# A change to a kernel

A Trainium2 kernel in raw Bass. Each change is traced through the code before it is run; then its result is given, and at the end why.

## The inputs

From the reference program:

~~~python
D_MODEL = 1024
BATCH = 1
SEQ = 256
DEPTH = 2
N_MEM = 256
D_MIX = D_MODEL
CONV_HEADS = 4
CONV_DIM = D_MIX // 4
CONV_WIDTH = 3
REC_HEADS = 4
REC_DIM = D_MIX // 2
REC_HEAD_DIM = REC_DIM // REC_HEADS
REC_EXPAND = 128
REC_FDIM = REC_HEADS * REC_EXPAND
CHUNK = 64
POOL_DIM = D_MIX - CONV_DIM - REC_DIM
POOL_WINDOWS = (2, 4, 8, 16)
POOL_GROUP = POOL_DIM // len(POOL_WINDOWS)
D_IN = 3 * CONV_DIM + 2 * REC_FDIM + 2 * REC_DIM + POOL_DIM
CA_HEADS = 4
CA_HEAD_DIM = D_MODEL // CA_HEADS
D_FF = 2816
ALPHA = (2.0 * DEPTH) ** 0.25
BETA = (8.0 * DEPTH) ** -0.25
LN_EPS = 1e-5
RMS_EPS = 1e-6
GRID_W = 64
CTX_LEN = 256
N_MIXERS = 2
N_HEADS = 8
N_KV_HEADS = 2
HEAD_DIM = D_MODEL // N_HEADS
KV_REP = N_HEADS // N_KV_HEADS
QKV_DIM = (N_HEADS + 2 * N_KV_HEADS) * HEAD_DIM
Q_BLOCK = 128
WINDOW = 128
ROPE_THETA = 10000.0
NEG_INF = -1e30
N_WINDOW_LAYERS = DEPTH // N_MIXERS
PEER_HEADS = 8
PEER_TOPK = 16
N_KEYS = 128
N_EXPERTS = N_KEYS * N_KEYS
PEER_QDIM = 256
def setup_inputs(seed=0):
    out = dict(first_inputs(seed))
    for name, value in second_inputs(seed + 1).items():
        if name != "x":
            out[name + "_2"] = value
    return out
def setup_inputs(seed=0):
    import zlib
    import numpy as np
    out = dict(_drawn_inputs(seed))
    spreads = {}
    factors = {'rec_norm_g': 8.0,
     'pool_scale': 7.025,
     'norm1_gain_2': 8.0,
     'norm2_gain_2': 4.326,
     'q_norm_gain_2': 8.0,
     'k_norm_gain_2': 8.0,
     'attn_sinks_2': 8.0}
    for name, (base, spread) in spreads.items():
        noise = np.random.default_rng([zlib.crc32(name.encode()), seed]).standard_normal(out[name].shape)
        drawn = base * np.exp(spread * noise) if base else spread * noise
        out[name] = __import__('jax').numpy.asarray(drawn.astype(out[name].dtype))
    for name, factor in factors.items():
        out[name] = (out[name] * factor).astype(out[name].dtype)
    return out
~~~

## The kernel

This version passes the check below. Parts that the changes do not touch are left out, as marked.

~~~python
from contextlib import ExitStack, contextmanager
import numpy as np
import concourse.bass as bass
from concourse import mybir
F32 = mybir.dt.float32
BF16 = mybir.dt.bfloat16
U32 = mybir.dt.uint32
U8 = mybir.dt.uint8
ALU = mybir.AluOpType
ACT = mybir.ActivationFunctionType
AX = mybir.AxisListType.X
P = 128
D = 1024
KT = D // P
T = 256
NB = T // P
L = 2
# ... lines 18 to 36 left out
WR = 4
MIX_CHUNKS = 64
ADA_CHUNKS, QKV_CHUNKS, WO_CHUNKS, PQ_CHUNKS = 48, 12, 8, 16
# ... lines 40 to 42 left out
FIRST_ADA = 12
ROW_TILES = ADA_CHUNKS - FIRST_ADA
SECOND_CHUNKS = QKV_CHUNKS + WO_CHUNKS + PQ_CHUNKS
PQ_AT = QKV_CHUNKS + WO_CHUNKS
LAYER_1 = FIRST_ADA + SECOND_CHUNKS
# ... lines 48 to 53 left out
ROW_LOADS = (FIRST_ADA - WR + QKV_CHUNKS + WO_CHUNKS + 2 * PQ_CHUNKS) // WR + CTX_MOD_ROWS + 1
# ... lines 55 to 64 left out
QUERY_PARTS = (0, 2), (2, 4), (4, 8), (8, 12), (12, 16)
QUERY_BANKS = 0, 1, 0, 1, 0
SCORE_AT = 0, 512, 0, 1024, 1536
LAST_PART = len(QUERY_PARTS) - 1
AHEAD_CHUNKS = QUERY_PARTS[LAST_PART][0]
# ... lines 70 to 94 left out
CONSTS = dict(ident=128, mean_d=128, rot=128, cos=256, sin=256, rcount=512, restart=256,
# ... lines 96 to 99 left out
    at, out = 0, {}
# ... lines 101 to 104 left out
AHEAD = dict(chunk_done=WR, gate_done=2, up_done=2, down_done=2, row_used=GR, h_done=1, z_done=1, hidden_done=1)
class Lane:
    def __init__(self, eng, refills=()):
        self.eng, self.refills, self.loops, self.count = eng, refills, [], {}
    def begin(self, name):
        return 0 if name in self.refills else AHEAD.get(name, 0)
    def now(self, sem, back=0):
        v = self.count.setdefault(sem.name, self.begin(sem.name)) - back
        for reg, per in self.loops:
            if per.get(sem.name):
                v = reg * per[sem.name] + v
        return v
    def skip(self, sem, by):
        self.count[sem.name] = self.count.get(sem.name, self.begin(sem.name)) + by
# ... lines 119 to 121 left out
    def adds(self, sem, by=1):
        self.skip(sem, by)
        return by
# ... lines 125 to 135 left out
def program(nc, a, out):
    with ExitStack() as ctx:
        def sems(names):
            return [ctx.enter_context(nc.semaphore(n)) for n in names.split()]
# ... lines 140 to 144 left out
        (silu_done, hidden_done, resid_done, resid_pairs, mean_done, centred_done, square_done, square_pairs, var_done,
         std_done, scaled_done, h_done) = sems(
            "silu_done hidden_done resid_done resid_pairs mean_done centred_done square_done square_pairs var_done "
            "std_done scaled_done h_done")
# ... lines 149 to 160 left out
        (sq2_done, ms2_done, std2_done, norm2_done, mod2_done) = sems(
            "sq2_done ms2_done std2_done norm2_done mod2_done")
# ... lines 163 to 172 left out
        (mod_row_taken, mod_tm_in, row_step, row_summed) = sems("mod_row_taken mod_tm_in row_step row_summed")
# ... lines 174 to 186 left out
        def sb(name, cols, dt=F32):
            return ctx.enter_context(nc.sbuf_tensor(name, [P, cols], dt))
# ... lines 189 to 195 left out
        x_t = view(sb("x_t", KT * T), 0, KT, T)
# ... lines 197 to 215 left out
        first = sb("first", L * n_first)
# ... lines 217 to 242 left out
        ident, mean_d, rot = const("ident"), const("mean_d"), const("rot")
        cos, sin, restart, iota = const("cos"), const("sin"), const("restart"), const("iota")
        rcount = const("rcount", 2, T)
        ALL, FIRST_BLOCK, LAST_BLOCK = slice(0, T), slice(0, P), slice(P, T)
# ... lines 247 to 274 left out
        sq2 = view(arena, 0, KT, T)
# ... lines 276 to 304 left out
        top_iu = arena[:, 12544:12800].bitcast(U32).rearrange("p (j k) -> p j k", k=TOPK)
        cand2 = view(arena, 12800, PEER_H, TOPK * TOPK)
        onehot = [arena[:, at:at + D].bitcast(BF16).rearrange("p (h k a) -> p h k a", k=TOPK, a=TOPK)
                  for at in (8192, 12800)]
        pscore2 = view(arena, 14848, 2 * PEER_H, N_KEYS)
        products = [view(arena, 16896 + D * i, D) for i in range(2)]
        ada_row = [view(arena, at, 512) for at in (16896, 18532)]
        mod_row = view(arena, 6144, 512)
        row_acc = view(arena, 6656, 512)
        mod_tm = view(mem_tile, 6 * T, P)
        mod_rows = nc.dram_tensor("mod_rows", (2, ADA_CHUNKS * P), F32, kind="Internal").ap()
        ps_a = ctx.enter_context(nc.psum_tensor("ps_a", [P, 2048], F32))
        ps_b = ctx.enter_context(nc.psum_tensor("ps_b", [P, 1024], F32))
        ps_c = ctx.enter_context(nc.psum_tensor("ps_c", [P, 512], F32))
        ps_d = ctx.enter_context(nc.psum_tensor("ps_d", [P, 512], F32))
        acc_t = view(ps_a, 0, KT, T)
        def query_place(l, i):
            return (l * N_PAIRS + 1 + i) % PAIRS
        block = ctx.enter_context(nc.Block())
        @block.sync
# ... lines 325 to 331 stand in the diff
                turns = n // WR
                per = {f"weights_{s}": 16 for s in range(WR)}
                if turns > 2:
                    with sp.loop(turns, chunk_done=WR, **per) as i:
                        for s in range(WR):
# ... lines 337 to 343 stand in the diff
                    fw[:, ft % 2, part, :],
                    a["ffn"][bass.ds(tile, 1), part, :, :].rearrange("a p c -> (a p) c")).then_inc(
                    ff_in[part][ft % 2], sp.adds(ff_in[part][ft % 2], 16))
            chunk_loads(a["second_w"], 0, WR)
            for s in range(WR):
                eng.dma_start(rows[:, GR - WR + s, :], a["second_w"][WR + s]).then_inc(early_in[s], 16)
            eng.dma_start(consts[:, :], a["consts"]).then_inc(consts_in, 16)
            eng.dma_start(ctx_t, a["ctx_t"]).then_inc(ctx_in, 16)
            chunk_loads(a["second_w"], 2 * WR, FIRST_ADA - 2 * WR)
            eng.dma_start(first[:, :], a["vecs1"]).then_inc(first_in, 16)
            eng.dma_start(subk, a["subk"]).then_inc(subk_in, 16)
            def mod_row_loads(i):
                chunk_loads(a["second_w"], LAYER_1 + WR * ROW_AT[i], WR)
            chunk_loads(a["second_w"], FIRST_ADA, QKV_CHUNKS)
            mod_row_loads(0)
            chunk_loads(a["second_w"], FIRST_ADA + QKV_CHUNKS, WO_CHUNKS)
            mod_row_loads(1)
            chunk_loads(a["second_w"], FIRST_ADA + PQ_AT, PQ_CHUNKS)
            eng.dma_start(masks_u32[:, :], a["masks"]).then_inc(x_mem_masks_in, 16)
            eng.dma_start(x_t, a["x_t"]).then_inc(x_mem_masks_in, 16)
            eng.dma_start(mem_t, a["mem_t"]).then_inc(x_mem_masks_in, 16)
            chunk_loads(a["second_w"], FIRST_ADA + PQ_AT, PQ_CHUNKS)
# ... lines 366 to 369 left out
            for l in range(L):
                mix_at, row_at = l * MIX_CHUNKS, CTX_MOD_ROWS + 4 * l
                for w in range(2):
# ... lines 373 to 376 left out
                        mod_row_loads(row_at)
                    else:
                        chunk_loads(a["mix_w"], mix_at + (MIX_CHUNKS - WR), WR)
                        mod_row_loads(row_at + 1)
                        mod_row_loads(row_at + 2)
                    with sp.loop(FT_TURNS, **ff_turn) as i:
                        for ft in range(FT_STEP):
                            for part in range(3):
                                ff_loads(i * FT_STEP + (l * (2 * FT) + (w * FT + 2 + ft)), ft, part)
                    if w == 0:
                        chunk_loads(a["mix_w"], mix_at, MIX_CHUNKS - WR)
                    else:
                        mod_row_loads(row_at + 3)
            def query_loads(l, at, i0, i1):
                for i in range(i0, i1):
                    eng.dma_start(pairs[:, query_place(l, i), :, :],
                                  a["second_w"][at + PQ_AT + 2 * i:at + PQ_AT + 2 * i + 2].rearrange(
                                      "a p c -> p a c")).then_inc(query_in[i], 16)
            mod_row_loads(MOD_ROWS - 2)
            chunk_loads(a["second_w"], FIRST_ADA, 2 * WR)
# ... lines 397 to 404 stand in the diff
                eng.wait_ge(out_done, 16 * MOD_ROWS // 2)
            eng.dma_start(mod_tm[0:2 * ADA_CHUNKS, :], mod_rows.rearrange("c (j t) -> (c j) t", t=P)).then_inc(
                mod_tm_in, 16)
            chunk_loads(a["second_w"], FIRST_ADA + QKV_CHUNKS + WR, WO_CHUNKS - WR)
            chunk_loads(a["second_w"], FIRST_ADA + PQ_AT + AHEAD_CHUNKS, PQ_CHUNKS - AHEAD_CHUNKS)
            chunk_loads(a["second_w"], FIRST_ADA + QKV_CHUNKS, WO_CHUNKS + PQ_CHUNKS)
            chunk_loads(a["second_w"], LAYER_1 + ADA_CHUNKS, 4)
            eng.wait_ge(chunk_done, sp.now(chunk_done))
            eng.dma_start(window, a["window"]).then_inc(window_in, 16)
            eng.wait_ge(pair_used, N_PAIRS)
            query_loads(1, LAYER_1 + ADA_CHUNKS, 0, 4)
            chunk_loads(a["second_w"], LAYER_1 + ADA_CHUNKS + WR, QKV_CHUNKS - WR)
            query_loads(1, LAYER_1 + ADA_CHUNKS, 4, AHEAD_CHUNKS // 2)
            chunk_loads(a["second_w"], LAYER_1 + ADA_CHUNKS + QKV_CHUNKS, WO_CHUNKS)
            chunk_loads(a["second_w"], LAYER_1 + ADA_CHUNKS + PQ_AT + AHEAD_CHUNKS, PQ_CHUNKS - AHEAD_CHUNKS)
            chunk_loads(a["second_w"], LAYER_1 + ADA_CHUNKS + QKV_CHUNKS, WO_CHUNKS + PQ_CHUNKS)
            eng.wait_ge(x_final, sp.next(x_final, KT + (L * NB - 1) * KT))
            eng.dma_start(out[:, :, FIRST_BLOCK], x_t[:, :, FIRST_BLOCK]).then_inc(stored, 16)
            for k in range(0, KT, KT // 2):
                ks = slice(k, k + KT // 2)
                eng.wait_ge(x_final, sp.next(x_final, KT // 2))
                eng.dma_start(out[:, ks, LAST_BLOCK], x_t[:, ks, LAST_BLOCK]).then_inc(stored, 16)
            eng.wait_ge(stored, 48)
        @block.gpsimd
        def _(eng):
# ... lines 430 to 433 left out
            def gather(table, where, at=0, n=SLOTS):
                per = {f"rows_{s}": 32 for s in range(GR)}
                with po.loop(n // (2 * GR), row_used=2 * GR, idx_now_done=2, **per) as i:
                    for half in range(2):
                        eng.wait_ge(row_used, po.now(row_used, -1))
                        G.tensor_copy(
                            idx_now[:, half, :], where[:, bass.ds(i * (2 * GR) + (at + half * GR), GR)]).then_inc(
                                idx_now_done, po.adds(idx_now_done))
                        eng.wait_ge(idx_now_done, po.now(idx_now_done))
                        for s in range(GR):
                            eng.wait_ge(row_used, po.next(row_used))
                            pause()
                            G.indirect_dma_start(
                                rows[:, s, :], None, table,
                                bass.IndirectOffsetOnAxis(ap=idx_now[:, half, s:s + 1], axis=0)).then_inc(
# ... lines 449 to 462 left out
            with po.loop(L, idx_done=1, **slots) as l:
                eng.wait_ge(idx_done, po.next(idx_done))
                pause()
                gather(rows_of_tables, idx[:, bass.ds(l, 1), :].rearrange("p a s -> p (a s)"))
                gather(rows_of_tables, idx_v[:, bass.ds(l, 1), :].rearrange("p a s -> p (a s)"))
# ... lines 468 to 470 left out
            for l in range(L):
                for n in range(N_PAIRS):
# ... lines 473 to 478 left out
                    if 1 <= n <= AHEAD_CHUNKS // 2:
                        eng.wait_ge(query_used, po.next(query_used, 2))
                    slot = (l * N_PAIRS + n) % PAIRS
                    G.indirect_dma_start(
                        pairs[:, slot, :, :].rearrange("p c d -> p (c d)"), None, a["peer_uv"],
                        bass.IndirectOffsetOnAxis(ap=idx[:, b, s:s + 1], axis=0)).then_inc(
                            pairs_in[slot], po.adds(pairs_in[slot], 16))
        @block.tensor
        def _(eng):
# ... lines 488 to 492 left out
            def acc_groups(src, cols=ALL, ready=None, at=0):
                for j in range(KT):
                    w = chunk((j + at) % WR)
                    for k in range(KT):
                        if ready and j == 0:
                            ready(k)
                        ins = mm(acc_t[:, j, cols], w[:, k * P:(k + 1) * P], src[:, k, cols], start=k == 0,
                                 stop=k == KT - 1)
                    ins.then_inc(chunk_done, pe.adds(chunk_done))
            def fm_group(c, bank, src, act_ready=None, between=None):
                for t in range(2):
# ... lines 504 to 506 left out
                    for k in range(KT):
                        if t == 0 and act_ready:
                            act_ready(k)
                        ins = mm(bank[:, t * T:(t + 1) * T], w[:, k * P:(k + 1) * P], src[:, k, :],
                                 start=k == 0, stop=k == KT - 1)
                    ins.then_inc(chunk_done, pe.adds(chunk_done))
            def tm_group(c, bank, src):
                w = [chunk((c + t) % WR) for t in range(2)]
                for b in range(NB):
                    for k in range(KT):
                        ins = mm(bank[:, b * T:(b + 1) * T], src[:, k, b * P:(b + 1) * P],
# ... lines 518 to 520 left out
            def mean_of(src, bank, weights, ready, n_ready):
                for k in range(KT):
                    if k % (KT // n_ready) == 0:
                        eng.wait_ge(ready, pe.next(ready))
                    ins = mm(bank, weights, src[:, k, :], start=k == 0, stop=k == KT - 1)
                return ins
# ... lines 527 to 555 left out
            def mod_row_free():
                if pe.now(mod_row_taken):
                    eng.wait_ge(mod_row_taken, pe.now(mod_row_taken))
            def rms(cols=ALL):
                mean_of(sq2[:, :, cols], ps_c[:, cols], mean_d, sq2_done, 4).then_inc(ms2_done, pe.adds(ms2_done))
            def mod_ready(k):
                eng.wait_ge(mod2_done, pe.next(mod2_done))
            def qk_stats(n, g, rope):
# ... lines 564 to 566 left out
                mm(ps_a[:, D:D + 512], mean_d, view(arena, 9216 + 512 * g, 512), start=True, stop=True).then_inc(
# ... lines 568 to 574 left out
            def last_keys_values():
                for t in range(2):
                    for k in range(KT):
                        if t == 0:
                            mod_ready(k)
                        ins = mm(ps_b[:, t * T + P:(t + 1) * T], wring[:, t, k * P:(k + 1) * P], h2[:, k, LAST_BLOCK],
                                 start=k == 0, stop=k == KT - 1)
                    ins.then_inc(chunk_done, pe.adds(chunk_done))
                for k in range(KT):
                    ins = mm(ps_b[:, 512 + T:1024], h2[:, k, LAST_BLOCK],
# ... lines 585 to 587 left out
            def qkv(rope):
# ... lines 589 to 592 left out
                else:
                    fm_group(0, ps_b[:, 0:512], h2, mod_ready)
                    mod_row_free()
# ... lines 596 to 626 left out
            def half_weights(h, probs_h, over_h):
                eng.wait_ge(s_prob, pe.next(s_prob))
                for j in range(4):
                    for r in range(2):
                        at = j % 2 * T + r * P
                        ins = mm((ps_c, ps_d)[j // 2][:, at:at + P], probs_h[:, r, j * P:(j + 1) * P],
# ... lines 633 to 644 left out
            def block_attention(l):
# ... lines 646 to 656 left out
                if l == 0:
                    mod_row_free()
# ... lines 659 to 666 left out
            def attention(blocks, windowed, units=NB * GROUPS):
# ... lines 668 to 686 left out
                for u in range(units):
# ... lines 688 to 690 left out
                    for j in blocks:
                        if u or j >= 2:
                            eng.wait_ge(pt_taken, pe.next(pt_taken))
                        for r in range(REP):
                            ins = mm((ps_c, ps_d)[j % 2][:, r * P:(r + 1) * P], probs[u % 2][:, r, j * P:(j + 1) * P],
# ... lines 696 to 708 left out
            def first_scores(l):
                rms(FIRST_BLOCK)
# ... lines 711 to 715 left out
                for i in range(LAST_PART):
# ... lines 717 to 724 left out
                    if i == 1:
                        if l == 0:
                            eng.wait_ge(mods_done, 7)
                        for k in range(KT):
                            ins = nc.tensor.transpose((ps_c, ps_d)[k // 4][:, k % 4 * P:(k % 4 + 1) * P],
# ... lines 730 to 758 left out
            def peer_scores():
                rms()
# ... lines 761 to 763 left out
                for b in range(NB):
                    for g in range(PQ_CHUNKS // WR):
                        if b == 0 and g == 1:
                            mod_row_free()
# ... lines 768 to 786 left out
            def weighted_sums(l):
                def ctx_piece(n):
                    if n == CTX_MEAN:
                        rms()
                    elif n == X_MEAN:
                        rms(FIRST_BLOCK)
# ... lines 793 to 822 left out
                    elif n == CTX_STATS:
                        eng.wait_ge(qk_sq_done, pe.next(qk_sq_done))
                        mm(ps_d[:, :], mean_d, view(arena, 9216 + 512 * 4, 512), start=True, stop=True).then_inc(
# ... lines 826 to 828 left out
                def second_block(n):
                    if n in LAST_QUERIES:
                        t = LAST_QUERIES.index(n)
                        query_product(LAST_PART, AHEAD_CHUNKS + t, chunk(t)).then_inc(chunk_done, pe.adds(chunk_done))
# ... lines 833 to 852 left out
                    if n == B1_MEAN:
                        mean_of(sq_b, ps_c[:, LAST_BLOCK], mean_d, sq2_done, 4).then_inc(ms2_done, pe.adds(ms2_done))
                    if n in PQ_SLOTS:
                        i = PQ_SLOTS.index(n)
                        if i == 0:
                            for k in range(KT):
                                eng.wait_ge(mod2_done, pe.next(mod2_done))
                            for k in range(KT):
                                ins = nc.tensor.transpose(ps_a[:, D + k * P:D + (k + 1) * P], h2[:, k, LAST_BLOCK],
# ... lines 862 to 865 left out
                        query_chunk(i // WR, i % WR, LAST_BLOCK)
# ... lines 867 to 923 left out
            rms()
# ... lines 925 to 930 left out
            mod_row_free()
# ... lines 932 to 937 left out
            def feed_forward(h_ready):
                for j in range(4):
                    mm(ps_a[:, j * 512:(j + 1) * 512], zeros[:, 0:P], zeros[:, :], start=True, stop=False,
                       skip_group_check=True)
                def gate_up(ft, first=False):
                    bank = ps_b[:, (ft % 2) * 512:(ft % 2 + 1) * 512]
                    for part in range(2):
                        eng.wait_ge(ff_in[part][ft % 2], pe.next(ff_in[part][ft % 2], 16))
                        for k in range(KT):
                            if first and part == 0:
                                h_ready(k)
                            ins = mm(bank[:, part * T:(part + 1) * T], fw[:, ft % 2, part, k * P:(k + 1) * P],
                                     x_t[:, k, :], start=k == 0, stop=k == KT - 1)
                        ins.then_inc(ff_done[part], pe.adds(ff_done[part]))
                def down(ft, last=False):
                    eng.wait_ge(hidden_done, pe.next(hidden_done))
                    eng.wait_ge(ff_in[2][ft % 2], pe.next(ff_in[2][ft % 2], 16))
                    for j in range(KT):
                        ins = mm(acc_t[:, j, :], fw[:, ft % 2, 2, j * P:(j + 1) * P], hidden[:, ft % 2, :],
                                 start=False, stop=last, skip_group_check=True)
                        if j == KT - 1:
                            ins.then_inc(down_done, pe.adds(down_done))
                        elif last and j % 2:
                            ins.then_inc(acc_done, pe.adds(acc_done))
                gate_up(0, True)
                mod_row_free()
                per = {f"{n}_in_{s}": 16 * FT_STEP // 2 for n in ("gate", "up", "down") for s in range(2)}
                with pe.loop(FT_TURNS, hidden_done=FT_STEP, gate_done=FT_STEP, up_done=FT_STEP, down_done=FT_STEP,
                             **per):
                    for q in range(FT_STEP):
                        gate_up(q + 1)
                        down(q)
                gate_up(FT - 1)
                down(FT - 2)
                pe.skip(chunk_done, WR)
                for arrived in weights_in:
                    pe.skip(arrived, 16)
                eng.wait_ge(chunk_done, pe.now(chunk_done))
                mm(ps_d[0:2, :], mean_d[:, 0:2], row_acc, start=True, stop=True).then_inc(
                    row_summed, pe.adds(row_summed))
                pe.skip(mod_row_taken, 1)
                down(FT - 1, True)
            def mean_of_pairs(bank, ready):
                for j in range(4):
                    eng.wait_ge(ready, pe.next(ready))
                    ins = mm(bank, mean_d, sq[:, 2 * j, :], start=j == 0, stop=j == 3)
                return ins
            def layer_norm(between):
                between(0, 4)
                mean_of_pairs(ps_c[:, 0:T], resid_pairs).then_inc(mean_done, pe.adds(mean_done))
                between(4, 8 if between == mod_row_between else 11)
                if between != mod_row_between:
                    mod_row_free()
                mean_of_pairs(ps_d[:, 0:T], square_pairs).then_inc(var_done, pe.adds(var_done))
                between(8 if between == mod_row_between else 11, 16)
            def mod_row_between(i0, i1):
                if i0 == 0:
                    mod_row_free()
# ... lines 996 to 1001 left out
                    ins = mm(ps_b[:, b * T:(b + 1) * T], mem_t[:, k, b * P:(b + 1) * P],
                             wring[:, k // 4, (k % 4) * T:(k % 4 + 1) * T], start=k == 0, stop=k == KT - 1)
                    if b == NB - 1 and k % 4 == 3:
                        ins.then_inc(chunk_done, pe.adds(chunk_done))
                if i1 == 2 * KT:
                    pe.skip(z_done, 1)
            def key_between(i0, i1):
                for i in range(i0, i1):
                    t, k = i // KT, i % KT
                    if k == 0:
                        chunk(2 + t)
                    ins = mm(ps_b[:, 512 + t * T:512 + (t + 1) * T], wring[:, 2 + t, k * P:(k + 1) * P], mem_t[:, k, :],
                             start=k == 0, stop=k == KT - 1)
                    if k == KT - 1:
                        ins.then_inc(chunk_done, pe.adds(chunk_done))
                if i1 == 2 * KT:
                    pe.skip(z_done, 1)
            def h_take(k):
                eng.wait_ge(h_done, pe.next(h_done))
            def h_have(k):
# ... lines 1022 to 1028 stand in the diff
                    odd = (g + 1 if g < 12 else g) % 2
                    bank = ps_b[:, odd * 512:(odd + 1) * 512]
                    if tm:
                        tm_group(c, bank, src)
                    else:
                        fm_group(c, bank, src, ready)
                    pe.skip(z_done, 1)
                def level(i):
                    eng.wait_ge(qk_done, pe.next(qk_done))
                    if i >= 2:
                        eng.wait_ge(level_taken, pe.next(level_taken))
                    q, k = (z_q, z_f) if i == 0 else qk[i % 2]
                    for b in range(NB if i < 8 else 1):
                        for h in range(REC_H):
                            ks = slice(b * P, (b + 1) * P)
                            qs = ks if i < 8 else slice(P, 2 * P)
                            ins = mm(ps_a[:, (i % 2) * 1024 + b * 512 + h * P:(i % 2) * 1024 + b * 512 + (h + 1) * P],
                                     k[:, h, ks], q[:, h, qs], start=True, stop=True)
                    ins.then_inc(level_done, pe.adds(level_done))
                for g in range(4):
                    group(g, 2 * g + 2, x_t, h_take if g == 0 else None)
                for g in range(4, 12):
                    group(g, 2 * g + 2, x_t, tm=g < 6)
# ... lines 1052 to 1065 left out
                for j in range(2):
                    eng.wait_ge(o_square_done, pe.next(o_square_done))
                    ins = mm(ps_a[:, j * 512:(j + 1) * 512], mean_d, view(arena, 8704 + 512 * j, 512),
# ... lines 1069 to 1083 left out
                for g in range(20, 24):
                    group(g, 2 * g, x_t, h_take if g == 20 else None)
# ... lines 1086 to 1094 left out
                ca_scores(1)
                for b in range(NB):
                    eng.wait_ge(cprob_done, pe.next(cprob_done))
                    for m in range(NB):
                        for h in range(CA_H):
                            ins = nc.tensor.transpose((ps_c, ps_d)[m][:, h * P:(h + 1) * P],
                                                      ca_e[b][:, h, m * P:(m + 1) * P], ident)
                        ins.then_inc(cpt_done, pe.adds(cpt_done))
                    eng.wait_ge(cpt_taken, pe.next(cpt_taken, 2))
                    if b:
                        eng.wait_ge(co_taken, pe.next(co_taken))
                    for h in range(CA_H):
                        for c in range(2):
                            for m in range(NB):
                                v = ca_v[:, h, m, :] if h else ca_v0[:, m, :]
                                ins = mm(ps_b[:, (2 * h + c) * P:(2 * h + c + 1) * P], v[:, c * P:(c + 1) * P],
                                         ca_pt[:, m, h, :], start=m == 0, stop=m == 1)
                    ins.then_inc(co_done, pe.adds(co_done))
                eng.wait_ge(co_taken, pe.next(co_taken))
                acc_groups(ca_o)
# ... lines 1115 to 1125 stand in the diff
                first_scores(l)
                weighted_sums(l)
                if l == 0:
                    eng.wait_ge(roped, pe.next(roped))
        @block.scalar
        def _(eng):
            ac = Lane(eng)
            def act(out, in_, func, **k):
                return nc.scalar.activation(out, in_, func, **k)
            def squares(src, ready=None, cols=ALL):
                for j in range(4):
                    if ready is not None:
                        eng.wait_ge(ready, ac.next(ready, 2))
                    act(
                        sq2[:, 2 * j:2 * j + 2, cols], src[:, 2 * j:2 * j + 2, cols], ACT.Square).then_inc(
                            sq2_done, ac.adds(sq2_done))
            def deviation(cols=ALL):
                eng.wait_ge(ms2_done, ac.next(ms2_done))
                act(std[:, cols], ps_c[:, cols], ACT.Sqrt, bias=eps[:, 1:2]).then_inc(std2_done, ac.adds(std2_done))
            def modulate(l, part, who, cols=ALL):
                for k in range(KT):
                    if k % 2 == 0:
                        eng.wait_ge(norm2_done, ac.next(norm2_done))
                    act(h2[:, k, cols], h2[:, k, cols], ACT.Identity, scale=gains[:, l, part, k, who:who + 1],
                                            bias=mods[:, l, 24 * part + k, who:who + 1]).then_inc(
                                                mod2_done, ac.adds(mod2_done))
            def rms(src, l, part, who, ready=None, cols=ALL):
                squares(src, ready, cols)
                deviation(cols)
                modulate(l, part, who, cols)
# ... lines 1156 to 1210 left out
            def half_weights(pt_h):
                for i in range(2):
                    eng.wait_ge(pt_done, ac.next(pt_done))
                    act(pt_h[:, 2 * i:2 * i + 2, :], (ps_c, ps_d)[i][:, :].rearrange("p (j t) -> p j t", t=T),
# ... lines 1215 to 1234 left out
            def attention(blocks, sink, units=NB * GROUPS):
# ... lines 1236 to 1245 left out
                for u in range(units):
# ... lines 1247 to 1249 left out
                    for j in blocks:
                        eng.wait_ge(pt_done, ac.next(pt_done))
                        act(pt[:, j, :], (ps_c, ps_d)[j % 2][:, :], ACT.Copy).then_inc(pt_taken, ac.adds(pt_taken))
# ... lines 1253 to 1261 left out
            def first_scores(l):
                ac.skip(chunk_done, WO_CHUNKS)
                rms(x_t, l, 1, 0, x_added, FIRST_BLOCK)
# ... lines 1265 to 1268 left out
                act(h_tm[:, 0, 0:512], ps_c[:, :], ACT.Copy)
# ... lines 1270 to 1293 left out
            def peer_scores(src, l, who):
                ac.skip(chunk_done, WO_CHUNKS)
                rms(src, l, 1, who, x_added)
# ... lines 1297 to 1315 left out
            def weighted_sums(l):
                def second_block(n):
# ... lines 1318 to 1324 left out
                    if n == B1_ADD:
                        ac.skip(chunk_done, WO_CHUNKS)
                        for j in range(4):
                            eng.wait_ge(x_added, ac.next(x_added, 2))
                            act(sq_b[:, 2 * j:2 * j + 2, :], x_t[:, 2 * j:2 * j + 2, LAST_BLOCK], ACT.Square).then_inc(
                                sq2_done, ac.adds(sq2_done))
                    if n == B1_STD:
                        deviation(LAST_BLOCK)
                    if n == B1_NORM:
                        modulate(l, 1, 0, LAST_BLOCK)
# ... lines 1335 to 1376 left out
                def ctx_piece(n):
# ... lines 1378 to 1380 left out
                    elif n == CTX_STD:
                        deviation()
                    elif n == CTX_MOD:
                        modulate(1, 0, 1)
# ... lines 1385 to 1387 left out
                    elif n == X_RMS:
                        eng.wait_ge(x_final, ac.now(x_final, -KT))
                        squares(x_t, cols=FIRST_BLOCK)
                    elif n == X_STD:
                        deviation(FIRST_BLOCK)
                    elif n == X_MOD:
                        modulate(1, 0, 0, FIRST_BLOCK)
# ... lines 1395 to 1414 left out
            eng.sem_inc(h_done, AHEAD["h_done"])
# ... lines 1416 to 1426 left out
            deviation()
            ada_row_take(2)
            eng.wait_ge(gains_done, ac.next(gains_done))
            modulate(0, 0, 1)
# ... lines 1431 to 1434 left out
            def feed_forward():
                def tile(ft):
                    eng.wait_ge(up_done, ac.next(up_done))
                    act(
                        silu[:, ft % 2, :], ps_b[:, (ft % 2) * 512:(ft % 2) * 512 + T], ACT.Silu).then_inc(
                            silu_done, ac.adds(silu_done))
                tile(0)
                with ac.loop(FT_TURNS, up_done=FT_STEP, silu_done=FT_STEP, hidden_done=FT_STEP):
                    for q in range(FT_STEP):
                        eng.wait_ge(hidden_done, ac.now(hidden_done))
                        tile(q + 1)
                        ac.skip(hidden_done, 1)
                eng.wait_ge(hidden_done, ac.now(hidden_done))
                tile(FT - 1)
                ac.skip(hidden_done, 2)
            def layer_norm(n):
# ... lines 1451 to 1458 left out
                for k in range(KT):
                    if k % 2 == 0:
                        eng.wait_ge(scaled_done, ac.next(scaled_done))
                    act(x_t[:, k, :], r[:, k, :], ACT.Identity, scale=vec(cur, fc, "ln_g", n * KT + k),
                                         bias=vec(cur, fc, "ln_b", n * KT + k)).then_inc(h_done, ac.adds(h_done))
            for l in range(L):
                row_at = CTX_MOD_ROWS + 4 * l
                eng.wait_ge(layer_vecs, ac.next(layer_vecs))
                feed_forward()
# ... lines 1468 to 1526 left out
                        ins = act(ca_e[b][:, h, :], ps_a[:, b * 1024 + h * T:b * 1024 + (h + 1) * T], ACT.Exp,
                                  scale=CA_SCALE, bias=stats[:, 24 + 4 * b + h:25 + 4 * b + h],
                                  accum_out=stats[:, 32 + 4 * b + h:33 + 4 * b + h])
                    ins.then_inc(cexp_done, ac.adds(cexp_done))
                for b in range(NB):
                    if b:
                        eng.wait_ge(co_done, ac.now(co_done))
                    for m in range(NB):
                        eng.wait_ge(cpt_done, ac.next(cpt_done))
                        act(ca_pt[:, m, :, :], (ps_c, ps_d)[m][:, :], ACT.Copy).then_inc(cpt_taken, ac.adds(cpt_taken))
                    eng.wait_ge(co_done, ac.next(co_done))
                    for j in range(2):
                        ins = act(ca_o[:, 4 * j:4 * j + 4, b * P:(b + 1) * P],
                                  ps_b[:, j * 512:(j + 1) * 512].rearrange("p (k t) -> p k t", t=P), ACT.Copy)
                    ins.then_inc(co_taken, ac.adds(co_taken))
                ac.skip(chunk_done, KT)
                layer_norm(2)
                mod_row_take(row_at + 1, 1, mod_row)
                feed_forward()
                mod_row_take(row_at + 2, 2, mod_row)
                layer_norm(3)
# ... lines 1548 to 1555 stand in the diff
                else:
                    ac.skip(x_final, KT)
                    rms(x_t, l, 0, 0, x_final, LAST_BLOCK)
                qkv(l, 2, True)
                block_attention(l)
                first_scores(l)
                weighted_sums(l)
        @block.vector
        def _(eng):
            ve = Lane(eng, ("down_done",))
            V = nc.vector
            def bcast(ap, *shape):
                return ap.to_broadcast([P, *shape])
            def modulation(l, j0, j1, product):
                at = sc_["ada_b"][0] + ADA_CHUNKS * l
                V.tensor_tensor(mods[:, l, j0:j1], product,
                                bcast(second[:, at + j0:at + j1].unsqueeze(2), j1 - j0, 2),
                                ALU.add).then_inc(mods_done, ve.adds(mods_done))
            def gain(l, part):
                eng.wait_ge(mods_done, ve.now(mods_done))
# ... lines 1576 to 1594 left out
            def rms(src, cols=ALL):
                n = cols.stop - cols.start
                eng.wait_ge(std2_done, ve.next(std2_done))
                V.reciprocal(std[:, cols], std[:, cols]).then_inc(dve_step, ve.adds(dve_step))
                eng.wait_ge(dve_step, ve.now(dve_step))
                for j in range(4):
                    V.tensor_tensor(h2[:, 2 * j:2 * j + 2, cols], src[:, 2 * j:2 * j + 2, cols],
                                                         bcast(std[:, cols].unsqueeze(1), 2, n), ALU.mult).then_inc(
                                                             norm2_done, ve.adds(norm2_done))
# ... lines 1604 to 1690 left out
            def gated_add(x, ps, l, part, who, added, ready=None, tiles=0, cols=ALL):
# ... lines 1692 to 1697 left out
            def best_step(step, values, left, top, at):
                if step == 2:
                    return V.match_replace(left, top[:, 0:8], values, LOWEST)
                src, best = (values, slice(0, 8)) if step < 2 else (left, slice(8, 16))
                if step in (0, 3):
                    return V.max(top[:, best], src)
                return V.max_index(at[:, best], top[:, best], src)
# ... lines 1705 to 1791 left out
            def sum_slot(s, w, acc, first=False):
                eng.wait_ge(rows_in[s], ve.next(rows_in[s], 16))
                if first:
# ... lines 1795 to 1805 left out
            def turn_begin(summing, i, at):
                eng.wait_ge(dve_step, ve.now(dve_step))
                if summing:
                    eng.wait_ge(row_used, ve.now(row_used))
                    V.tensor_copy(stage[:, :], wts[:, bass.ds(i * TURN_SLOTS + at, TURN_SLOTS)]).then_inc(
# ... lines 1811 to 1818 left out
            def turn_end(summing, i, at):
                if not summing:
                    eng.wait_ge(row_used, ve.now(row_used))
                    V.tensor_copy(dots[:, bass.ds(i * TURN_SLOTS + at, TURN_SLOTS)], stage[:, :]).then_inc(
# ... lines 1823 to 1836 left out
            def gated_add_block(l, b):
                for k in range(KT):
# ... lines 1839 to 1843 left out
                    tokens = x_t[:, k, b * P:(b + 1) * P]
# ... lines 1845 to 1847 left out
            def weighted_sums(l):
# ... lines 1849 to 1857 left out
                def second_block(n):
# ... lines 1859 to 1862 left out
                    if n == B1_ADD:
                        eng.wait_ge(chunk_done, ve.next(chunk_done, WO_CHUNKS))
                        for k in range(KT):
                            V.scalar_tensor_tensor(x_t[:, k, LAST_BLOCK], ps_a[:, D + k * P:D + (k + 1) * P],
                                                   mods[:, l, 16 + k, 0:1], x_t[:, k, LAST_BLOCK], ALU.mult,
                                                   ALU.add).then_inc(x_added, ve.adds(x_added))
                    if n == B1_NORM:
                        rms(x_t, LAST_BLOCK)
                        ve.skip(chunk_done, PQ_CHUNKS)
                def slots(n0, n1):
                    for n in range(n0, n1):
# ... lines 1874 to 1877 left out
                        if l == 0 and n == X_NORM:
                            rms(x_t, FIRST_BLOCK)
                        if l == 0 and n == CTX_NORM:
                            rms(ctx_t)
# ... lines 1882 to 1914 left out
            def lower_bounds():
# ... lines 1916 to 1918 left out
                raw = [vec(first, fc, "lb", l * n_first, 4) for l in range(L)]
# ... lines 1920 to 1939 left out
                for l in range(L):
                    V.tensor_scalar(
                        vec(first, fc, "omlb", l * n_first, 4), raw[l], -1.0, 1.0, ALU.mult, ALU.add).then_inc(
# ... lines 1943 to 1955 left out
            ve.skip(chunk_done, FIRST_ADA - WR)
            rms(ctx_t)
            eng.wait_ge(ada_done, ve.next(ada_done, FIRST_ADA // WR))
            modulation(0, 0, FIRST_ADA, ps_d[:, 0:2 * FIRST_ADA].rearrange("p (j w) -> p j w", w=2))
            modulation(0, FIRST_ADA, 16, ada_cols[:, 0:URGENT_TILES, :])
            gain(0, 0)
            ada_tiles(EARLY_TILES)
            ve.skip(chunk_done, QKV_CHUNKS)
# ... lines 1964 to 1967 left out
            def project_out(x, l, who, tiles=0, cols=ALL):
                gated_add(x, acc_t, l, 0, who, x_added, chunk_done, tiles, cols)
            modulation(0, 16, 24, ada_cols[:, 16 - FIRST_ADA:24 - FIRST_ADA, :])
# ... lines 1971 to 1973 left out
            modulation(0, 24, 40, ada_cols[:, 24 - FIRST_ADA:40 - FIRST_ADA, :])
            gain(0, 1)
            eng.wait_ge(x_added, ve.now(x_added))
            rms(ctx_t)
            lower_bounds()
            ada_tiles(G2_TILES)
            modulation(0, 40, 48, ada_cols[:, 40 - FIRST_ADA:, :])
# ... lines 1981 to 2048 left out
            def feed_forward(l, w, h, summing):
                at = SLOTS - FF_SLOTS if summing else 0
                hidden_tile(0)
                some_slots(summing, h, at, HEAD_SLOTS, acc_first)
                with ve.loop(FT_TURNS, up_done=FT_STEP, silu_done=FT_STEP, down_done=FT_STEP, hidden_done=FT_STEP,
                             **per_turn) as i:
                    turn_begin(summing, i, at + HEAD_SLOTS)
                    for q in range(FT_STEP):
                        hidden_tile(q + 1)
                        turn_slots(summing, h, q * FT_SLOTS, FT_SLOTS, acc_first)
                    turn_end(summing, i, at + HEAD_SLOTS)
                mod_row_sums(l, w)
                hidden_tile(FT - 1)
                if summing:
                    phase_end(summing, h, acc_first)
            def layer_norm(fed=True, r=resid):
# ... lines 2065 to 2068 left out
                for j in range(4):
# ... lines 2070 to 2075 left out
                    V.scalar_tensor_tensor(
                        r[:, 2 * j:2 * j + 2, :], x_t[:, 2 * j:2 * j + 2, :], ALPHA, acc_t[:, 2 * j:2 * j + 2, :],
# ... lines 2078 to 2083 left out
                for j in range(4):
                    V.tensor_tensor(
                        r[:, 2 * j:2 * j + 2, :], r[:, 2 * j:2 * j + 2, :],
                        bcast(ps_c[:, 0:T].unsqueeze(1), 2, T), ALU.subtract).then_inc(
# ... lines 2088 to 2100 left out
            for l in range(L):
                eng.wait_ge(h_done, ve.now(h_done))
                V.tensor_copy(
                    cur[:, :], first[:, bass.ds(l * n_first, n_first)]).then_inc(layer_vecs, ve.adds(layer_vecs))
# ... lines 2105 to 2108 left out
                else:
                    feed_forward(l, 0, h_ctx, False)
# ... lines 2111 to 2215 left out
                src, n = pool_u, 1
                for g, dst in enumerate((pool_s[0], pool_s[1], pool_s[0], pool_s[1])):
                    t, half = g // 2, slice(64 * (g % 2), 64 * (g % 2) + 64)
                    V.tensor_tensor(dst[:, :, 2 * n - 1:], src[:, :, 2 * n - 1:], src[:, :, n - 1:T + 16 - n],
# ... lines 2220 to 2223 left out
                    src, n = dst, 2 * n
# ... lines 2225 to 2249 left out
                ve.skip(chunk_done, 2 + KT)
                for b in range(NB):
                    eng.wait_ge(cs_done, ve.next(cs_done))
                    mx, neg = stats[:, 48 + 4 * b:52 + 4 * b], stats[:, 24 + 4 * b:28 + 4 * b]
                    V.tensor_reduce(
                        mx, view(ps_a, b * 1024, CA_H, T), AX, ALU.max).then_inc(dve_step, ve.adds(dve_step))
                    eng.wait_ge(dve_step, ve.now(dve_step))
                    V.tensor_scalar(neg, mx, -CA_SCALE, None, ALU.mult).then_inc(cmax_done, ve.adds(cmax_done))
                for b in range(NB):
                    eng.wait_ge(cexp_done, ve.next(cexp_done))
                    rs = stats[:, 32 + 4 * b:36 + 4 * b]
                    V.reciprocal(stats[:, 48 + 4 * b:52 + 4 * b], rs).then_inc(dve_step, ve.adds(dve_step))
                    eng.wait_ge(dve_step, ve.now(dve_step))
                    V.tensor_tensor(
                        ca_e[b], ca_e[b], bcast(stats[:, 48 + 4 * b:52 + 4 * b].unsqueeze(2), CA_H, T),
                        ALU.mult).then_inc(cprob_done, ve.adds(cprob_done))
                some_slots(True, h_ctx, sum(MIX_SUMS[:2]), MIX_SUMS[2], acc_first)
                layer_norm(False)
                ve.skip(chunk_done, WR)
                feed_forward(l, 1, h_ctx, True)
# ... lines 2270 to 2276 stand in the diff
                    ve.skip(chunk_done, 2 * WR)
                ve.skip(chunk_done, QKV_CHUNKS)
                for g in (4, 0, 1):
                    qk_norm(g, True, T)
                half_max(l, 0, HALF_AT[0])
                qk_norm(2, True, T, 0, lambda: half_over(l, 0, over_c[0]))
                half_max(l, 1, HALF_AT[1])
                qk_norm(3, True, T, 0, lambda: half_over(l, 1, over_c[1]))
                half_max(l, 2, HALF_AT[2])
                half_max(l, 3, HALF_AT[3])
                half_over(l, 2, over_c[0])
                half_over(l, 3, over_c[1])
                project_out(x_t, l, 0, 0, FIRST_BLOCK)
                eng.wait_ge(x_added, ve.now(x_added))
                rms(x_t, FIRST_BLOCK)
                if l == 0:
                    eng.wait_ge(po_tm_done, ve.next(po_tm_done))
                    gated_add(ctx_t, acc_t, 0, 1, 1, x_final)
                    eng.wait_ge(ada_done, ve.next(ada_done))
                    by_who = ps_d[:, 0:2 * ADA_CHUNKS].rearrange("p (w j) -> p j w", w=2)
# ... lines 2297 to 2299 left out
                ve.skip(chunk_done, PQ_CHUNKS - AHEAD_CHUNKS)
                weighted_sums(l)
                eng.wait_ge(x_final, ve.now(x_final))
def shape_constants():
    t = np.arange(T)
    c = {"ident": np.eye(P), "mean_d": np.full((P, P), 1.0 / D)}
# ... lines 2306 to 2330 left out
def laid_out(x):
# ... lines 2332 to 2344 left out
    for l in range(L):
# ... lines 2346 to 2353 left out
        if l == 0:
            secw.append(ada_chunks(x["ada_w_2"][0][:, :FIRST_ADA * P]))
# ... lines 2356 to 2374 left out
    return dict(consts=consts, masks=masks, window=window, vecs1=np.concatenate(vecs1, 1),
                vecs2=np.concatenate([parts[n].reshape(P, -1) for n in SECOND], 1),
                x_t=act(x["x"][0]), mem_t=act(x["mem"][0]), ctx_t=act(x["ctx_2"][0]), ffn=np.concatenate(ffn),
                mix_w=np.concatenate(mixw), second_w=np.concatenate(secw),
                ada_rows=row_chunks(x["ada_w_2"][0][:, FIRST_ADA * P:]),
# ... lines 2380 to 2396 left out
~~~

## The check

Each version is built for the chip and then run in the instruction-level simulator with its race detector on. The run must end, and the outputs must be finite and agree with the reference within bounds. A version can fail by a data race, a semaphore race, a deadlock, NaN or inf, wrong values, a read of memory that it has not written, or a refusal by the build. The simulator fills memory that was never written with NaN and refuses most reads of bytes that still belong to an earlier tile.

## Change 1, to the kernel above

~~~diff
--- before.py
+++ after.py
@@ -325,7 +325,7 @@
         def _(eng):
             sp = Lane(eng, ("chunk_done", "gate_done", "up_done", "down_done"))
             eng.dma_start(second[:, :], a["vecs2"]).then_inc(vecs_in, 16)
-            def chunk_loads(src, at, n):
+            def chunk_loads(src, at, n, first=0):
                 def load(s, row):
                     eng.wait_ge(chunk_done, sp.next(chunk_done))
                     eng.dma_start(wring[:, s, :], row).then_inc(weights_in[s], sp.adds(weights_in[s], 16))
@@ -337,7 +337,7 @@
                             load(s, src[bass.ds(i * WR + (at + s), 1), :, :].rearrange("a p c -> (a p) c"))
                 else:
                     for j in range(n):
-                        load(j % WR, src[bass.ds(at + j, 1), :, :].rearrange("a p c -> (a p) c"))
+                        load((first + j) % WR, src[bass.ds(at + j, 1), :, :].rearrange("a p c -> (a p) c"))
             def ff_loads(tile, ft, part):
                 eng.wait_ge(ff_done[part], sp.next(ff_done[part]))
                 eng.dma_start(
@@ -397,8 +397,10 @@
             for done in ff_done:
                 eng.wait_ge(done, AHEAD[done.name] + L * 2 * FT)
             eng.wait_ge(row_used, GR + 4 * SLOTS)
-            query_loads(0, FIRST_ADA, 0, AHEAD_CHUNKS // 2)
-            chunk_loads(a["second_w"], FIRST_ADA + 2 * WR, QKV_CHUNKS - 2 * WR)
+            for i in range(0, AHEAD_CHUNKS // 2, 2):
+                query_loads(0, FIRST_ADA, i, i + 2)
+                if i < QKV_CHUNKS - 2 * WR:
+                    chunk_loads(a["second_w"], FIRST_ADA + 2 * WR + i, 2, i)
             mod_row_loads(MOD_ROWS - 1)
             chunk_loads(a["second_w"], FIRST_ADA + QKV_CHUNKS, WR)
             for out_done in mod_row_out:
@@ -1022,7 +1024,7 @@
                 if k == 0:
                     eng.wait_ge(h_done, pe.now(h_done))
             for l in range(L):
-                feed_forward(h_have)
+                feed_forward(h_take if l else h_have)
                 layer_norm(value_between)
                 def group(g, c, src, ready=None, tm=False):
                     eng.wait_ge(z_done, pe.now(z_done, 1))
@@ -1115,11 +1117,14 @@
                 layer_norm(mod_row_between)
                 feed_forward(h_take)
                 layer_norm(mod_row_between)
-                pe.skip(h_done, KT)
+            pe.skip(h_done, KT)
             for l in range(L):
-                rms(LAST_BLOCK if l else ALL)
                 if l == 0:
+                    mean_of(sq2, ps_c[:, 0:T], mean_d, sq2_done, KT).then_inc(ms2_done, pe.adds(ms2_done))
+                    mod_row_free()
                     mod_row_part(1, 0, WR)
+                else:
+                    rms(LAST_BLOCK)
                 qkv(1 + l)
                 block_attention(l)
                 acc_groups(o_t, FIRST_BLOCK, heads_ready)
@@ -1548,8 +1553,8 @@
                 mod_row_take(row_at + 3, 1, mod_row)
             for l in range(L):
                 if l == 0:
-                    eng.wait_ge(h_done, ac.now(h_done))
-                    rms(x_t, 0, 0, 0)
+                    deviation()
+                    modulate(0, 0, 0)
                     mod_row_take(MOD_ROWS - 2, 1, ada_row[0])
                     eng.wait_ge(mod_row_out[1], ac.now(mod_row_out[1]))
                     ac.skip(x_final, KT)
@@ -2270,7 +2275,10 @@
                 layer_norm()
                 ve.skip(chunk_done, WR)
                 ve.skip(h_done, 4 * KT)
-            eng.wait_ge(h_done, ve.now(h_done))
+            for k in range(KT):
+                eng.wait_ge(h_done, ve.now(h_done, KT - 1 - k))
+                V.tensor_tensor(sq2[:, k, :], x_t[:, k, :], x_t[:, k, :], ALU.mult).then_inc(
+                    sq2_done, ve.adds(sq2_done))
             for l in range(L):
                 rms(x_t, LAST_BLOCK if l else ALL)
                 if l == 0:
~~~

### Trace

1. Hunks in order.
 - `chunk_loads` gains `first=0`; the unrolled branch uses slot `(first + j) % WR` of `wring`, `weights_in`.
 - The sync queue interleaves `query_loads(0, ...)` (`pairs`, `query_in`) with `chunk_loads` of four QKV chunks.
 - PE: the first `feed_forward` uses `h_take if l else h_have` (`h_done`, `x_t`, `ps_b`).
 - PE: `pe.skip(h_done, KT)` leaves the layer loop; the l == 0 mean takes eight `sq2_done` waits into `ps_c[:, 0:T]`; a `mod_row_free()` is added.
 - ACT: the `h_done` wait and `rms(x_t, 0, 0, 0)` become `deviation()` and `modulate(0, 0, 0)`.
 - DVE: one `h_done` wait becomes eight, each followed by a square into `sq2[:, k, :]` that raises `sq2_done`.

2. Sync, slots and rows. `AHEAD_CHUNKS` is `QUERY_PARTS[4][0]` = 12, so the loop runs i = 0, 2, 4. `QKV_CHUNKS - 2 * WR` is 4. Trip 0 loads queries 0 and 1, then rows FIRST_ADA+8 and +9 into slots (0+0)%4 = 0 and 1. Trip 2 loads queries 2 and 3, then rows +10 and +11 into slots 2 and 3. Trip 4 loads queries 4 and 5 only. n = 2 gives turns = 0, hence the unrolled branch. Rows, slots and the `weights_in[s]` counts equal those of one call with n = 4. Without `first`, rows +10 and +11 would have gone to slots 0 and 1; `chunk_loads(a["second_w"], FIRST_ADA + 2 * WR + i, 2, i)` closes that. The other calls keep first = 0.

3. Can the interleaving deadlock? Query loads 2 to 5 now stand behind `eng.wait_ge(chunk_done, sp.next(chunk_done))` for QKV chunks 8 to 11. Those waits need earlier chunks to be used by `mod_row_part(1, 0, WR)` and `qkv(1 + l)`. The queries are wanted in `first_scores(l)`, which PE issues after `qkv`, `block_attention` and `acc_groups`. No printed use of a query product precedes it, so chunk progress does not depend on the delayed loads. `query_loads` itself waits on nothing, and the `ff_done` and `row_used` waits protecting `pairs` still stand before the loop.

4. PE, `h_done` counts. The base is 1 (AHEAD, raised by `eng.sem_inc(h_done, AHEAD["h_done"])`). Each layer has four layer norms of KT = 8 increments, so 33 after layer 0 and 65 after layer 1. Before, layer 0 ended with a skip of 8 and layer 1 opened with a wait for 33. Now layer 0 leaves PE at 25, and in layer 1 `h_take(0)` waits 26, `h_take(7)` waits 33. After the loop PE is at 57, and the single skip brings it to 65. The remaining waits in layer 1 therefore see the same numbers as before.

5. Does starting on k = 0 alone endanger a buffer? `gate_up(0, True)` reads `x_t[:, k, :]` after that k's increment on the very ACT instruction that wrote it. It writes `ps_b[:, 0:512]`. The last FF tiles used that bank for ft = 20, whose readers precede `hidden_done`, waited for in `down`. The zeroing matmuls of `ps_a` already ran before any `h_ready`, and its reader in the layer norm precedes `resid_pairs`. In the second gate-up of that phase, `ps_b[:, 512:1024]` comes after `mod_row_free()`. DVE still waits for the whole 33 before overwriting `cur`. This closes.

6. DVE waits. `ve.skip(h_done, 4 * KT)` per layer leaves 65. `ve.now(h_done, KT - 1 - k)` is 58 for k = 0, 61 for k = 3, 65 for k = 7. The last layer norm raises 58 to 65 in k order, on the instructions writing `x_t[:, k, :]`. Each square therefore reads a finished slice. Both inputs and the output are F32 in SBUF at partition 0, legal for VectorE.

7. Does `sq2` overwrite something that ACT still reads? `sq2 = view(arena, 0, KT, T)` covers columns 0 to 2047, k at 256k. ACT may still read `r[:, k + 1, :]` while DVE writes slice k. The placement of `resid` is in lines left out. If it shared column 0 with the same layout, slice k of `r` has been read when h_done counts k; if it lies elsewhere there is no overlap. Only a shifted overlap would race, and no printed line shows one. The printed neighbours `mod_row` at 6144 and `row_acc` at 6656 are clear of 2047, so a late `mod_row_take` on ACT is no conflict. Squares used by the variance matmul were consumed before `var_done`, hence before any of these h_done values.

8. `sq2_done` now has two incrementing engines. Can ACT's increments satisfy a wait meant for DVE's? All earlier ACT squares were consumed by PE `mean_of` waits long before. The next ACT squares are in `first_scores`, after `x_added`, and after ACT's `deviation()` has waited on `ms2_done`, which PE raises only after all eight DVE increments. In `mean_of(..., sq2_done, KT)`, `KT // n_ready` = 1, so each k waits one more: eight waits for eight increments. PE's count then matches for the later groups of four. ACT's and DVE's own counts are used only in `adds` in the printed lines. No ambiguity is seen.

9. Bank `ps_c`: PE now begins the mean before ACT has necessarily executed `mod_row_take(row_at + 3, 1, mod_row)`; formerly ACT's squares came after it. Could that take still be reading the bank PE writes? The part's output line is left out. `layer_norm` writes means into `ps_c` and `ps_d` amid `mod_row_between`, while `feed_forward` writes `ps_b[:, 0:512]` before its `mod_row_free()` and `qkv` does likewise. The protection is consistent with bank `ps_b[:, 512:1024]`, not `ps_c`. The mean's previous reader in `ps_c` was the DVE subtract, completed before `h_done`. The new `mod_row_free()` then stands before `mod_row_part(1, 0, WR)`, replacing the ordering lost with ACT's squares.

10. Could that `mod_row_free()` hang? It waits for ACT's last take, which stands before `deviation()` in ACT's order; that take needs PE's earlier mod-row work only. `ms2_done` is raised before the free. No cycle.

11. ACT and the normalisation. `deviation()` waits `ms2_done`, reads the complete `ps_c` and raises `std2_done`. DVE `rms(x_t, ALL)` waits for it, takes the reciprocal, writes `h2` and raises `norm2_done` four times; `modulate` waits four times. The removed ACT h_done wait guarded ACT's squares, which read `x_t` and wrote `sq2` and are gone. Nothing else of ACT reads `x_t` there. The value x·x times the mean weights equals Square's, so the numbers agree.

12. Weighing. Counts, slots and queue order match throughout. The riskiest new access is the DVE write of `sq2[:, k, :]` during ACT's final layer norm, covered by `eng.wait_ge(h_done, ve.now(h_done, KT - 1 - k))`, with the unseen placement of `resid` as the residual doubt. The second is the mean in `ps_c` ahead of the mod-row take, covered by bank use and `mod_row_free()`. The forecast is a pass.

Verdict before the run: it passes the check (chance of passing: 84 in 100).

### Result

The version passed the check. It also gave the right result on a Trainium2 chip.

## Why change 1 passed

A near version failed with a data race:

~~~text
PsumBankConflict: PSUM bank conflict (core 0): PE WRITE(ps_b) and the earlier Activation READ(ps_b) both use PSUM bank 5, partitions 0-31, and nothing orders them: the earlier instruction is Activation instruction #419 and engine PE is only synchronized with Activation instructions through #418.
Prior Instruction I-12675 : ACT Activation wait:S[mod_row_out_0]>=80 out=[dt.float32@arena_set+6144:[[19044, 2], [1, 512]]] in=[dt.float32@ps_b_set+512:[[1024, 2], [1, 512]], 0, 1, 0] func=ActivationFunctionType.Copy  update:S[mod_row_taken]++1
[cut]
~~~

From that version to this one:

~~~diff
--- before.py
+++ after.py
@@ -1122,4 +1122,5 @@
                 if l == 0:
                     mean_of(sq2, ps_c[:, 0:T], mean_d, sq2_done, KT).then_inc(ms2_done, pe.adds(ms2_done))
+                    mod_row_free()
                     mod_row_part(1, 0, WR)
                 else:
~~~

The place most easily broken is the start of PE's second-part code for l == 0. Before the change, ACT ran its `mod_row_take(row_at + 3, 1, mod_row)` and then, in `rms(x_t, 0, 0, 0)`, the squares. PE's wait on `sq2_done` therefore also showed that the take had read `ps_b`. The change gives the squares to DVE, so `sq2_done` no longer says anything about ACT's take, and without a further wait `mod_row_part(1, 0, WR)` would come directly after the mean.

The added `mod_row_free()` runs `eng.wait_ge(mod_row_taken, pe.now(mod_row_taken))` and restores the order.

The near version differs by that one line. Its message names a PE write of `ps_b` against an ACT Copy from `ps_b_set+512` into `arena_set+6144`, which is `mod_row`. That ACT instruction raises `mod_row_taken`, and PE was synchronised only through the one before it (#418 against #419). The message does not name the PE instruction; likely it is the first write in `mod_row_part(1, 0, WR)`. That two engines must not touch one PSUM bank and quadrant together is stated by the Trainium skill's PSUM page.

DVE's early squares are ordered after each `x_t` slice by `ve.now(h_done, KT - 1 - k)`.

The trace in hindsight. The forecast was right; step 9 decided it: the free stands before `mod_row_part(1, 0, WR)`, "replacing the ordering lost with ACT's squares". Its inference of the bank, `ps_b[:, 512:1024]`, rested on left-out lines; the near version's message, with `ps_b_set+512`, confirms it.

Step 5's "ft = 20" rests on FT, whose definition is left out; `D_FF` = 2816 over 128 columns a tile gives 22, so tile 20 is the last in `ps_b[:, 0:512]`, and `down(FT - 2)` waits for its `hidden_done`.

Step 10 is false in "that take needs PE's earlier mod-row work only": the message shows that the take also waits for `mod_row_out_0` to reach 80. The run that passed shows that this wait closes no cycle.

Step 7's doubt about where `resid` lies rested on left-out lines; the passing run reported no race there. The counts 25, 33, 57, 65 and 58 to 65 recount correctly.

To carry over. When a change moves work from one engine to another, list what each removed semaphore wait also proved about the old engine's earlier PSUM reads, and check that a wait on that engine still stands before the bank is written again.
